# A change to a kernel

A Trainium2 kernel in raw Bass. Each change is traced through the code before it is run; then its result is given, and at the end why.

## The inputs

From the reference program:

~~~python
D_MODEL = 1024
BATCH = 1
SEQ = 512
DEPTH = 1
MEM_LEN = 256
POOL_WINDOWS = (2, 4, 8, 16)
POOL_GROUPS = 4
POOL_GROUP_DIM = D_MODEL // 8
POOL_DIM = POOL_GROUPS * POOL_GROUP_DIM
MLA_HEADS = 8
QK_NOPE_DIM = 128
QK_ROPE_DIM = 64
V_HEAD_DIM = 128
Q_LORA_RANK = 384
KV_LORA_RANK = 256
MLA_V_DIM = MLA_HEADS * V_HEAD_DIM
ROPE_THETA = 10000.0
Q_BLOCK = 128
XATTN_HEADS = 4
XATTN_HEAD_DIM = 128
XATTN_DIM = XATTN_HEADS * XATTN_HEAD_DIM
N_BRANCHES = 3
IN_SPLIT_SIZES = (POOL_DIM, Q_LORA_RANK, KV_LORA_RANK, QK_ROPE_DIM, XATTN_DIM, N_BRANCHES * D_MODEL)
D_IN = sum(IN_SPLIT_SIZES)
N_GROUPS = 4
EXPERTS_PER_GROUP = 8
N_EXPERTS = N_GROUPS * EXPERTS_PER_GROUP
TOP_K = 2
D_EXPERT = D_MODEL // 4
MOE_BLOCK = 128
RMS_EPS = 1e-6
NEG_INF = -1e30
DEPTH_2 = 2
HEAD_DIM = 64
A_Q_HEADS = 8
A_KV_HEADS = 2
WINDOW = 128
B_HEADS = 8
WIN_ROWS = 8
WIN_COLS = 16
QCOLS = 16
KCOLS = QCOLS + WIN_COLS
C_Q_HEADS = 8
C_KV_HEADS = 2
A_Q = A_Q_HEADS * HEAD_DIM
BRANCH_WIDTH = A_Q
def setup_inputs(seed=0):
    out = dict(first_inputs(seed))
    for name, value in second_inputs(seed + 1).items():
        if name != "x":
            out[name + "_2"] = value
    return out
def setup_inputs(seed=0):
    import zlib
    import numpy as np
    out = dict(_drawn_inputs(seed))
    spreads = {}
    factors = {'gate_b': 3.481,
     'q_norm_g': 3.494,
     'mem_norm_g': 3.924,
     'b_router_group': 5.914,
     'b_router_expert': 4.364,
     'ffn1_norm_2': 4.73,
     'mix_norm_2': 8.0,
     'sink_a_2': 8.0,
     'rpb_b_2': 6.037,
     'qnorm_c_2': 8.0,
     'knorm_c_2': 8.0,
     'ffn2_norm_2': 4.974,
     'final_norm_2': 2.728}
    for name, (base, spread) in spreads.items():
        noise = np.random.default_rng([zlib.crc32(name.encode()), seed]).standard_normal(out[name].shape)
        drawn = base * np.exp(spread * noise) if base else spread * noise
        out[name] = __import__('jax').numpy.asarray(drawn.astype(out[name].dtype))
    for name, factor in factors.items():
        out[name] = (out[name] * factor).astype(out[name].dtype)
    return out
~~~

## The kernel

This version passes the check below. Parts that the changes do not touch are left out, as marked.

~~~python
import math
from contextlib import ExitStack, contextmanager
import numpy as np
import concourse.bass as bass
from concourse import mybir
F32 = mybir.dt.float32
F32R = mybir.dt.float32r
I32 = mybir.dt.int32
ALU = mybir.AluOpType
ACT = mybir.ActivationFunctionType
AX = mybir.AxisListType
P = 128
# ... lines 13 to 20 left out
N_ACC = 4
# ... lines 22 to 24 left out
WIN_COLS = 16
# ... lines 26 to 65 left out
class Tally:
# ... lines 67 to 70 left out
    def now(self, name):
        value = self.n.get(name, 0)
        for register, per in self.open:
            if per.get(name, 0):
                value = register * per[name] + value
        return value
    def next(self, name, k=1):
        self.n[name] = self.n.get(name, 0) + k
        return self.now(name)
    def half(self, name, plus):
        value = (self.n.get(name, 0) + plus) // 2
# ... lines 82 to 84 left out
    def acc(self, b=None):
        if b is None:
# ... lines 87 to 89 left out
    def loop(self, eng, times, first=0, **per):
        per = {(("acc", int(k[3:])) if k.startswith("acc") else k): v for k, v in per.items()}
        assert per["panel"] % 2 == 0, "a loop's body takes panels from both slots alike"
        before = dict(self.n)
# ... lines 94 to 98 left out
        did_all = {k: self.n.get(k, 0) - before.get(k, 0) for k in set(self.n) | set(before)}
        wrong = {k: did for k, did in did_all.items() if did not in (0, per.get(k, 0))}
        assert not wrong, f"the body of a loop counts {wrong}"
        for k, did in did_all.items():
            if did:
                self.n[k] = before.get(k, 0) + did * times
# ... lines 105 to 116 left out
PAIRED_LOOP = dict(panel=6, acc0=4, acc1=2, acc2=4, acc3=4, q=2, raw=2, tab0=2, tab1=2, p_max=20, p_scores=20,
                   p_turned=20, p_exp=20, p_copied=10, p_inverse=10, p_spread=4, parts=4)
# ... lines 119 to 121 left out
CLOSING_LOOP = dict(panel=6, acc0=4, acc1=2, acc2=2, acc3=4, q=2, raw=2, tab0=2, tab1=2, p_max=16, p_scores=16,
                    p_turned=16, p_exp=16, p_copied=8, p_inverse=8, p_spread=2, parts=2)
# ... lines 124 to 155 left out
def build(nc, mem, x, meta, positions, tables, g1, g2, tab, w8, w11, wexp, y, rows_in, rows_out):
# ... lines 157 to 161 left out
    with ctx:
        X = sb("X", [P, DC, L])
        at = nc.sbuf_base
        h_hi = sb("h_hi", [P, DC, L], F32R)
        e_h_hi = nc.alloc_sbuf_tensor_at("e_h_hi", [P, 2 * W_COLS], F32, offset=at)
        at = nc.sbuf_base
        h_lo = sb("h_lo", [P, DC, L], F32R)
        e_h_lo = nc.alloc_sbuf_tensor_at("e_h_lo", [P, 2 * W_COLS], F32, offset=at)
        at = nc.sbuf_base
        hid_hi = sb("hid_hi", [P, HID, L], F32R)
        e_hid_hi = nc.alloc_sbuf_tensor_at("e_hid_hi", [P, PARTS * W_COLS], F32, offset=at)
        at = nc.sbuf_base
# ... lines 174 to 177 left out
        at = nc.sbuf_base
        w_hi = sb("w_hi", [P, 2, WIDE * P], F32R)
        e_w_hi = nc.alloc_sbuf_tensor_at("e_w_hi", [P, W_COLS], F32, offset=at)
        at = nc.sbuf_base
# ... lines 182 to 203 left out
        ps = ctx.enter_context(nc.psum_tensor("ps", [P, 2 * N_ACC, BANK], F32))
# ... lines 205 to 229 left out
        hi_done = sem("hi_done")
        lo_done = sem("lo_done")
        acc_full = [sem(f"acc_full{i}") for i in range(N_ACC)]
# ... lines 233 to 269 left out
        e_in = [[sem(f"e_in{i}_{j}") for j in range(2 * PARTS)] for i in range(2)]
# ... lines 271 to 299 left out
        def grouped_pairs(kind, meta=True):
            windowed = kind == "a"
            pairs = []
            for j in range(4):
                for i in range(4):
# ... lines 305 to 307 left out
                    pairs.append(Pair(
# ... lines 309 to 312 left out
                        lambda h, bank, i=i: ps[rows_of_head(h), bank, P * i:P * (i + 1)],
# ... lines 314 to 318 left out
            last = 1 if windowed else 4
            n = P * last
            pairs.append(Pair(
                4 * META, lambda h: aux_flat[rows_of_head(h), META_QUERIES:META_QUERIES + P],
                [(lambda h, lo=META + P * k, hi=META + min(P * (k + 2), n): kb[rows_of_head(h), 0, lo:hi], P * k)
                 for k in range(0, last, 2)] + [(lambda h: kb[rows_of_head(h), 0, 0:META], n)],
                n + META, list(range(last)) + [META_TILE], lambda h, at: ps[rows_of_head(h), 2 * ACC_T + 1, at:at + 4 * META],
# ... lines 326 to 330 left out
        def blocked_pairs(meta=True):
            pairs = []
            for b in range(4):
                cols = slice(BLOCK_FROM[b], BLOCK_FROM[b] + KEY_COLS)
                table = lambda h, b=b: aux[:, h, TABLE_COLS * BLOCK_TYPE[b]:TABLE_COLS * (BLOCK_TYPE[b] + 1)]
                pairs.append(Pair(
# ... lines 337 to 340 left out
                    lambda h, bank, b=b: in_blocks(ps[rows_of_head(h), bank, :])[:, :, WIN_COLS * b:WIN_COLS * (b + 1)],
# ... lines 342 to 380 left out
            steps = []
            for half in range(2):
                for i in range(4):
                    n = P * (i + 1)
                    tok = slice(P * i, n)
                    steps.append(Step(
                        P, [(qb[:, half, tok], kb[:, half, 0:n], 0), (qb[:, 2 + half, tok], kr[:, 0:n], 0)], 0, n,
                        [P * j for j in range(i + 1)],
                        [(P * i, 0, P, [vb[:, half, j, :] for j in range(i + 1)], True, True)],
                        192 ** -0.5, "mask", masks[:, SEQ - n:SEQ], opens=i == 0, closes=i == 3, to=half))
            return steps
        def mem_steps():
            steps = []
            for hd in range(2):
                for i in range(4):
                    steps.append(Step(
                        P, [(qb[:, hd, P * i:P * (i + 1)], kb[:, hd, 0:MEM], 0)], 0, MEM, [0, P],
                        [(P * i, 0, P, [vb[:, hd, j, :] for j in range(2)], True, True)],
                        128 ** -0.5, opens=i == 0, closes=i == 3, to=hd))
            return steps
        def out_chunk(kind, base, s):
            where = {"mla": base * 2 + s.to, "mem": base * 2 + (MEM_O + s.to)}[kind]
            return slice(None), bass.ds(where, 1), slice(0, SEQ)
        def stretch(tile, at, n=E_COLS):
            dims = tile[:, :, :] if len(tile.shape) == 3 else tile[:, :, :, :]
            flat_ = dims.rearrange("p a b -> p (a b)") if len(tile.shape) == 3 else dims.rearrange("p a b c -> p (a b c)")
            return flat_[:, at:at + n]
        ident_r = stretch(hid_hi, PARTS * W_COLS, P)
        e_w = [[[tile[:, W_COLS * i:W_COLS * (i + 1)] for i in range(PARTS)] for tile in (e_hid_hi, e_hid_lo)],
               [[stretch(merged, 0, W_COLS), stretch(merged, W_COLS, W_COLS), e_h_hi[:, 0:W_COLS]],
                [e_h_lo[:, 0:W_COLS], e_h_lo[:, W_COLS:2 * W_COLS], e_h_hi[:, W_COLS:2 * W_COLS]]]]
        o_w = [e_w_hi[:, 0:W_COLS], e_w_lo[:, 0:W_COLS]]
        x_rows = [stretch(qb, 0), stretch(qb, E_COLS)]
        y_rows = [stretch(kb, 0), stretch(vb, 0)]
        h_rows = x_rows + y_rows
        x_cols = [stretch(aux, 0), p_all[:, 0:E_COLS], s_all[:, 0:E_COLS]]
        picked = [[stretch(merged, E_COLS * i) for i in range(4)], x_rows + x_cols[0:2]]
        indices = flat(cs[:, :, :]).bitcast(I32)
        row_index, weight_index = indices[:, 0:2 * STEPS], indices[:, 2 * STEPS:2 * STEPS + PARTS * OVERFLOW]
        at_column = stretch(aux, 0).rearrange("p (a c) -> p a c", a=8)
        past = p_all[:, 512:512 + 8 * (STEPS + 1)].rearrange("p (a n) -> p a n", a=8)
        in_step = p_all[:, 768:768 + 8 * STEPS].rearrange("p (a n) -> p a n", a=8)
        at_step = p_all[:, 1024:1024 + 16 * STEPS].rearrange("p (a n) -> p a n", a=8)
        e_act = [t32[:, i, 0:2 * P] for i in range(2)]
        a_cols = [t32[:, 2, 2 * P * i:2 * P * (i + 1)] for i in range(2)]
        o_act, o_cols = (t32[:, i, 2 * P:4 * P] for i in range(2))
        def place(n):
            return 3 * (n // 2) + 2 * (n % 2)
        def o_place(m):
            return 3 * m + 1
        def out_place(n):
            return place(n) - (n == BASE_STEPS - 1)
        def o_out_place(m):
            return o_place(m) + (m == OVERFLOW // 2 - 1)
        def e_used(n, i):
            return (up_used, 2 * n + i + 1) if i < 2 else (down_used, out_place(n) + 1)
        token_root = s_all[:, 440:444]
        logits_turned = p_all[0:N_GROUPS + EXPERTS, 0:SEQ]
        last_root = qb[:, 3, 0:SEQ]
        joint_sum = qb[:, 2, 0:SEQ]
        joint_gain, joint_weight = s_all[:, 448:448 + DC], sinks[:, 0:DC]
        def last_squares(c):
            return merged[:, c, :] if c else kb[:, 0, :]
        def squares_of(c):
            return s_sb[:, 2 * (c % 2), 0:L]
        block = ctx.enter_context(nc.Block())
        @block.tensor
        def _(pe):
            T = Tally()
            def halves(n):
                return [(0, 0, HALF), (1, HALF, HALF)] if n == L else [(0, 0, n)]
            def panel():
                slot = T.n.get("panel", 0) % 2
                pe.wait_ge(lo_done, T.next("panel") + 2)
                return slot
            def take(b=None):
                b, k = T.acc(b)
                pe.wait_ge(acc_free[b], k)
                return b
            def w(slot, j, n=P):
# ... lines 461 to 466 stand in the diff
                    if ready is not None:
                        pe.wait_ge(ready[0], ready[1] + k + 1)
                    for i, (u, v) in enumerate(((wh, ah), (wh, al), (wl, ah))):
                        for bank, at, m in halves(n):
                            ins = pe.matmul(ps[:, 2 * b + bank, 0:m], u, v[:, at:at + m],
                                            start=(k == 0 and i == 0), stop=(k == last and i == 2))
                ins.then_inc(acc_full[b], 1)
            def turn_values(vT, tiles, b=None):
                pe.wait_ge(raw_q, T.next("raw"))
                b = take(b)
                for t, (at, _) in enumerate(tiles):
                    ins = pe.transpose(ps[:, 2 * b + t // 4, P * (t % 4):P * (t % 4 + 1)], vT[:, at:at + P], ident)
                ins.then_inc(acc_full[b], 1)
            def h(k, n, at=0):
                return pair(h_hi, h_lo, k, n, at)
            def h_all(n, at=0):
                return [h(k, n, at) for k in range(DC)]
            def norm_sum(n, src=None):
                pe.wait_ge(sums_ready, T.next("sums"))
                b = take()
                src = merged[:, 0, :] if src is None else src
                for bank, at, m in halves(n):
                    ins = pe.matmul(ps[:, 2 * b + bank, 0:m], ones, src[:, at:at + m], start=True, stop=True)
                ins.then_inc(acc_full[b], 1)
            def small(lhs, rhs, n, b=None):
                pe.wait_ge(raw_q, T.next("raw"))
                b = take(b)
                for bank, at, m in halves(n):
# ... lines 495 to 500 stand in the diff
                pe.wait_ge(q_ready, T.next("q"))
                def scores(t):
                    s, b = steps[t], take(t % 2)
                    out = acc_flat(b)
                    last_of = {col: i for i, (_, _, col) in enumerate(s.scores)}
                    seen = set()
                    for i, (lhs, rhs, col) in enumerate(s.scores):
                        ins = pe.matmul(out[0:s.M, col:col + rhs.shape[-1]], lhs, rhs,
                                        start=col not in seen, stop=last_of[col] == i)
                        seen.add(col)
                    ins.then_inc(acc_full[b], 1)
                def turn(t):
                    s = steps[t]
                    pe.wait_ge(probs_ready, T.next("probs"))
                    take(ACC_T)
                    out = acc_flat(ACC_T)
                    for m, col in enumerate(s.turns):
                        ins = pe.transpose(out[:, P * m:P * (m + 1)], s_sb[:, t % (AHEAD + 1), col:col + P], ident)
                    ins.then_inc(acc_full[ACC_T], 1)
                def sum_values(t):
                    s = steps[t]
                    pe.wait_ge(acc_free[ACC_T], turned[t] + 1)
                    if s.opens:
                        take(ACC_O)
                    out = acc_flat(ACC_O)
                    for col, row, n, tiles, starts, stops in s.values:
                        for m, v in enumerate(tiles):
                            ins = pe.matmul(out[:, col:col + n], v, pT[:, t % 2, m, row:row + n],
                                            start=starts and m == 0, stop=stops and m == len(tiles) - 1)
                    if s.closes:
                        ins.then_inc(acc_full[ACC_O], 1)
                turned = {}
                for t in range(AHEAD):
                    scores(t)
                for t in range(len(steps)):
                    if t + AHEAD < len(steps):
                        scores(t + AHEAD)
                    turn(t)
                    turned[t] = T.now(("acc", ACC_T))
                    if t:
                        sum_values(t - 1)
                sum_values(len(steps) - 1)
            def paired_attention(pairs, shape, begun=None):
                scored, turned, exped = T.now("p_max"), T.now("p_turned"), T.now("p_exp")
                copied, inverted = T.now("p_copied"), T.now("p_inverse")
                for b in (0, 1, ACC_T):
                    pe.wait_ge(acc_free[b], T.now(("acc", b)) + 1)
                def scores(t):
                    s = pairs[t]
                    if shape.wide and t:
                        pe.wait_ge(p_max, scored + 2 * t)
                    elif t > 1:
                        pe.wait_ge(p_max, scored + 2 * (t - 1))
                    for k, (keys, col) in enumerate(s.keys):
                        for h in range(2):
                            rhs = keys(h)
                            n = rhs.shape[-1] if len(rhs.shape) == 2 else rhs.shape[-1] * rhs.shape[-2]
                            ins = pe.matmul(scores_of(shape, t, h)[:, col:col + n], s.query(h), rhs,
                                            start=True, stop=True)
                            if k == len(s.keys) - 1:
                                ins.then_inc(p_scores, 1)
                def turn(t, h):
                    s = pairs[t]
                    pe.wait_ge(p_exp, exped + 2 * t + h + 1)
                    if shape.wide and h:
                        pe.wait_ge(p_copied[0], copied + t + 1)
                    elif t:
                        pe.wait_ge(p_copied[1 if shape.wide else h], copied + t)
                    for m in range(len(s.tiles)):
                        ins = pe.transpose(turned_of(shape, h)[:, P * m:P * (m + 1)],
                                           slot_of(shape, t, h)[:, P * m:P * (m + 1)], ident)
                    ins.then_inc(p_turned, 1)
                def values(t):
                    s = pairs[t]
                    for h in range(2):
                        pe.wait_ge(p_copied[h], copied + t + 1)
                    if s.to == "meta":
                        take(ACC_T)
                        result, spread_to = 2 * P, 3 * P
                    else:
                        if s.opens:
                            take(ACC_O)
                        result, spread_to = 2 * ACC_O, 2 * ACC_O + 1
                    last = len(s.tiles) - 1
                    for m, tile in enumerate(s.tiles):
                        for h in range(2):
                            pe.matmul(s.out(h, result), vb_flat[:, P * tile + 64 * h:P * tile + 64 * h + 64],
                                      p_tiles(shape, t, h)[:, P * m:P * m + s.M], start=m == 0, stop=m == last)
# ... lines 589 to 592 left out
                    if s.closes:
                        ins.then_inc(acc_full[ACC_T if s.to == "meta" else ACC_O], 1)
                scores(0)
                if begun is not None:
                    begun()
                for t in range(len(pairs)):
                    if t + 1 < len(pairs):
                        if begun is not None and pairs[t + 1].late:
                            pe.wait_ge(q_ready, T.now("q") + 1)
                        scores(t + 1)
                    if begun is not None and t == 0:
# ... lines 604 to 613 left out
                T.next("parts", sum(s.closes for s in pairs))
                if begun is not None:
                    T.next("q")
            def merge(n, o_at, deep, written=None, at=0):
                chunks = 2 * BRANCH_CHUNKS if deep else BRANCH_CHUNKS
                acts = [pair(hid_hi, hid_lo, o_at + k, n, at) for k in range(chunks)]
                written = written or (acc_free[ACC_O], T.now(("acc", ACC_O)) + 1)
                with T.loop(pe, 2, **(MERGE8 if deep else MERGE4)):
                    for two in range(2):
                        if deep:
                            for one in range(2):
                                linear(n, h_all(n))
                                pe.wait_ge(*written)
                                linear(n, acts)
                        else:
# ... lines 629 to 631 left out
                            slot = panel()
                            for one in range(2):
                                product(take(), n, [w(slot, 4 * one + k) for k in range(4)], acts)
            def out_proj(n):
                ready = (merged_ready, T.now("merged"))
                T.next("merged", DC)
                for d in range(DC):
                    ready = ready if d == 0 else None
                    linear(n, [pair(hid_hi, hid_lo, k, n) for k in range(DC)], ready)
# ... lines 641 to 644 left out
            for first, n, of in ((0, SEQ, x_squares), (DC, MEM, mem_squares)):
                b = take()
# ... lines 647 to 649 left out
                ins.then_inc(acc_full[b], 1)
# ... lines 651 to 676 left out
            with T.loop(pe, MLA_PAIRS, **MLA_LOOP):
                slot = panel()
                product(take(), SEQ, [w(slot, k) for k in range(3)], cq)
                slot = panel()
                for half in range(2):
                    product(take(), SEQ, [w(slot, 3 * half + k) for k in range(3)], cq)
                small(table("rot64"), t32[:, 2, 0:SEQ], SEQ)
                for one in range(2):
                    slot = panel()
                    for half in range(2):
                        product(take(), SEQ, [w(slot, 2 * half + k) for k in range(2)], ckv)
# ... lines 688 to 696 left out
            slot = panel()
            for g in range(4):
                b = take()
                product(b, SEQ, [w(slot, g)], [pair(hid_hi, hid_lo, O4 + g, SEQ)])
# ... lines 701 to 703 left out
            ready = normed()
            slot = panel()
            b = take()
            n = N_GROUPS + EXPERTS
            for k in range(DC):
                pe.wait_ge(ready[0], ready[1] + (k + 1))
                wh, wl = w(slot, k, n)
                ah, al = h(k, SEQ)
                for i, (u, v) in enumerate(((wh, ah), (wh, al), (wl, ah))):
                    ins = pe.matmul(ps[0:n, 2 * b, :], u, v, start=(k == 0 and i == 0), stop=(k == DC - 1 and i == 2))
            ins.then_inc(acc_full[b], 1)
            pe.wait_ge(sums_ready, T.next("sums"))
            b_sums = take()
            for u in range(4):
                ins = pe.matmul(ps[:, 2 * b_sums, u:u + 1], merged[:, 0, P * u:P * (u + 1)], ones[:, 0:1], start=True, stop=True)
            ins.then_inc(acc_full[b_sums], 1)
            pe.wait_ge(acc_free[b], T.n[("acc", b)] + 1)
            b = take()
            for t in range(4):
                ins = pe.transpose(ps[:, 2 * b, n * t:n * (t + 1)], logits_turned[:, P * t:P * (t + 1)], ident[0:n, 0:n])
            ins.then_inc(acc_full[b], 1)
            pe.wait_ge(ident_ready, 1)
            for t in range(4):
                take(t)
# ... lines 728 to 731 left out
                ins.then_inc(acc_full[t], 1)
            pe.wait_ge(counts_ready, 1)
            pe.wait_ge(route_in, 16)
            b = take()
# ... lines 736 to 742 left out
            ins.then_inc(acc_full[b], 1)
            pe.wait_ge(counts_ready, 2)
            b = take()
            for a in range(8):
                ins = pe.matmul(ps[:, 2 * b, 0:2 * STEPS], at_column[:, a, :], at_step[:, a, :], start=a == 0, stop=a == 7)
            ins.then_inc(acc_full[b], 1)
# ... lines 749 to 755 left out
            def up_half(to, i, x_at, weights):
                for k in range(4 * i, 4 * i + 4):
                    cols = slice(BANK * (k % 4), BANK * (k % 4 + 1))
                    for e in range(2):
                        ins = pe.matmul(ps[CAP * e:CAP * (e + 1), to, :], x_at[:, P * k + CAP * e:P * k + CAP * (e + 1)],
                                        weights[e][:, cols], start=k == 0, stop=k == DC - 1)
                return ins
            def down_rows(a_at, weights):
                for f in range(2):
                    for half in range(2):
                        for e in range(2):
                            at = E_COLS * f + BANK * half
                            ins = pe.matmul(ps[CAP * e:CAP * (e + 1), 4 + half, :], a_at[:, P * f + CAP * e:P * f + CAP * (e + 1)],
                                            weights[e][:, at:at + BANK], start=f == 0, stop=f == 1)
# ... lines 770 to 843 left out
            for b in range(N_ACC):
                take(b)
            for t in range(4):
                pe.wait_ge(summed, t + 1)
                for c in range(DC):
                    ins = pe.transpose(ps[:, c, P * t:P * (t + 1)], picked[0][t][:, P * c:P * (c + 1)], ident)
                    if t == 3 and c % 2:
                        ins.then_inc(acc_full[c // 2], 1)
            b = take()
# ... lines 853 to 860 left out
            ins.then_inc(acc_full[b], 1)
            pe.wait_ge(joint_ready, 1)
            b = take()
            pe.matmul(ps[:, 2 * b, :], ones, joint_sum, start=True, stop=True).then_inc(acc_full[b], 1)
            def ffn(n=L):
                ready = normed()
                for g in range(GROUPS):
# ... lines 868 to 873 left out
                    linear(n, h_all(n), ready if g == 0 else None)
# ... lines 875 to 883 left out
                    def down(ready=None):
                        linear(n, [pair(hid_hi, hid_lo, k, n) for k in range(UNITS)], ready)
# ... lines 886 to 890 left out
            def mixer(n, at):
                meta = n == L
                ready = normed()
                tiles = token_tiles(True)
                for kind in "abc":
                    rot = table("rot64")
                    if kind == "b":
                        with T.loop(pe, 2, **(PAIRED_LOOP if meta else CLOSING_LOOP)):
                            for c in range(2):
# ... lines 900 to 902 left out
                                b = take()
# ... lines 904 to 906 left out
                                ins.then_inc(acc_full[b], 1)
                                b = take(0)
                                pe.transpose(ps[:, 2 * b, 0:P], t32[:, 0, 0:P], ident).then_inc(acc_full[b], 1)
# ... lines 910 to 912 left out
                    else:
                        def head_sums():
                            pe.wait_ge(squares, T.next("squares"))
                            b = take()
                            for bank, at, m in halves(L):
                                ins = pe.matmul(ps[:, 2 * b + bank, 0:m], pairs, squares_of(0)[:, at:at + m],
                                                start=True, stop=True)
                            ins.then_inc(acc_full[b], 1)
                        def query_sums(j):
                            pe.wait_ge(squares, T.next("squares"))
                            b = take()
# ... lines 924 to 930 left out
                            ins.then_inc(acc_full[b], 1)
                        linear(L, h_all(L), ready if kind == "a" else None)
# ... lines 933 to 951 left out
                    merge(n, O4, False, (parts_ready, T.now("parts")), at)
# ... lines 953 to 964 left out
        def _(act):
            T = Tally()
            def split(m, count, width=PANEL):
                slot = m % 2
                act.wait_ge(raw_in[slot], 16 * count + 16)
                act.activation(w_hi[:, slot, 0:width * P], raw[:, slot, 0:width * P], ACT.Copy).then_inc(hi_done, 1)
            def full(b=None):
                b, k = T.acc(b)
                act.wait_ge(acc_full[b], k)
# ... lines 974 to 981 left out
            def norm(n, n_squares=0, src=None, of=D, to_h=False, to=None):
# ... lines 983 to 987 left out
                root(b, as_acc(t32[:, 1, 0:n], n) if to is None else to, n, of)
# ... lines 989 to 992 left out
            def attention(steps, kind, base=0):
                def exps(t):
# ... lines 995 to 999 left out
                    out = s_sb[0:s.M, at, s.lo:s.hi + (s.sink is not None)]
# ... lines 1001 to 1026 left out
            def paired_attention(pairs, shape):
                base, turned = T.now("p_max"), T.now("p_turned")
                def exp(t, h):
# ... lines 1030 to 1032 left out
                    out = slot_of(shape, t, h)[0:s.M, 0:s.n + (s.sink is not None)]
# ... lines 1034 to 1061 left out
            def merge(n, deep, branch=None):
                with T.loop(act, 2, **(MERGE8 if deep else MERGE4)) as i:
                    def gate(d, use):
# ... lines 1065 to 1067 left out
                        if branch is None:
# ... lines 1069 to 1085 left out
            def several(n, then=PANEL):
                for _ in range(n):
# ... lines 1088 to 1126 left out
            with T.loop(act, MLA_PAIRS, **MLA_LOOP) as g:
# ... lines 1128 to 1131 left out
                for _ in range(2):
                    full()
                    last_of_panel()
                for _ in range(2):
# ... lines 1136 to 1322 left out
        def _(ve):
            T = Tally()
            def full(b=None):
                b, k = T.acc(b)
                ve.wait_ge(acc_full[b], k)
# ... lines 1328 to 1361 left out
            def norm_of_summed(n, src, gain, write, layer=None):
                ve.drain().then_inc(sums_ready, 1)
                if layer is not None:
                    ve.wait_ge(layer_in, layer)
                norm_tail(n, src, gain, DC, write)
            def sum_squares(total, tmp, parts):
                ve.tensor_tensor(total, parts[0], parts[0], ALU.mult)
                for part in parts[1:]:
# ... lines 1370 to 1403 left out
            def meta_values(b, bank):
                return ve.tensor_copy(vb_flat[0:META, P * META_TILE:P * (META_TILE + 1)], ps[0:META, 2 * b + bank, 0:P])
# ... lines 1406 to 1415 left out
            def turn_sum(v, tmp, n, outs, cos=None, at=0):
                ve.tensor_tensor(v, v, cs[:, 0, at:at + n] if cos is None else cos, ALU.mult)
# ... lines 1418 to 1420 left out
            low, high = slice(0, 64), slice(64, 128)
# ... lines 1422 to 1468 left out
            def paired_attention(pairs, shape, where, begun=None, later=None):
                scored, turned, exped, kept = T.now("p_scores"), T.now("p_turned"), T.now("p_exp"), T.now("p_spread")
                def first(t, h):
# ... lines 1472 to 1484 left out
                    if s.sink is not None:
# ... lines 1486 to 1520 left out
                if begun is not None:
                    begun()
                for t in range(len(pairs)):
# ... lines 1524 to 1532 left out
                    if later is not None and t == 1:
# ... lines 1534 to 1541 left out
                last = len(pairs) - 1
                if pairs[last - 1].closes:
                    finish(last - 1)
                    settle()
                weigh_out(last)
                finish(last)
# ... lines 1548 to 1597 left out
            def route():
# ... lines 1599 to 1670 left out
                for slot, one in enumerate((one_1, one_2)):
                    for j in range(N_GROUPS):
                        at = picks[:, per * EXPERTS * slot:per * EXPERTS * (slot + 1)]\
# ... lines 1674 to 1852 left out
            with T.loop(ve, MLA_PAIRS, **MLA_LOOP) as g:
# ... lines 1854 to 1856 left out
                rotated(t32[:, 2, 0:SEQ], s_sb[:, 1, 0:SEQ], SEQ,
                       [(low, qb[low, 2, 0:SEQ]), (high, qb[high, 3, 0:SEQ])])
# ... lines 1859 to 2195 left out
        def _(pool):
            T = Tally()
            pool.sem_inc(lo_done, 2)
            for tile in (e_w_hi, e_w_lo):
                pool.memset(tile[:, PANEL * P:WIDE * P], 0.0)
            def low_part(width):
                m = T.n.get("panel", 0)
                slot = m % 2
                pool.wait_ge(hi_done, T.next("panel"))
                cols = slice(0, width * P)
                pool.tensor_tensor(w_lo[:, slot, cols], raw[:, slot, cols], w_hi[:, slot, cols].bitcast(F32),
                                   ALU.subtract).then_inc(lo_done, 1)
# ... lines 2208 to 2273 left out
        def _(sp):
# ... lines 2275 to 2280 left out
            def load(width):
                m = T.n.get("panel", 0)
                sp.wait_ge(lo_done, T.next("panel"))
# ... lines 2284 to 2321 left out
            for t in range(4):
                for slot in range(2):
                    at = SEQ * slot + P * t
                    sp.dma_start(picked[slot][t], rows_out[at:at + P, :]).then_inc(picked_in[t], 16)
# ... lines 2326 to 2345 left out
    at = 0
# ... lines 2347 to 2352 left out
def constant_tables():
    t = np.zeros((P, N_COLUMNS), np.float32)
    def put(name, a):
        at, n = COLUMNS[name]
# ... lines 2357 to 2377 left out
    slot, tile = np.arange(8)[None, :] // 4, np.arange(8)[None, :] % 4
    put("ids", np.concatenate([SEQ * slot + P * tile + p[:, None], P * tile + p[:, None]], axis=1) - NONE)
# ... lines 2380 to 2382 left out
    after = np.where(p[None, :] <= p[:, None], 0, NEG)
    put("causal", np.concatenate([np.zeros((P, SEQ - P)), after], axis=1))
    before = np.where(p[None, :] >= p[:, None], 0, NEG)
# ... lines 2386 to 2400 left out
def weight_stream(a):
# ... lines 2402 to 2455 left out
    for l in range(LAYERS):
# ... lines 2457 to 2463 left out
        at = {"a": 0, "b": 768, "c": 2304}
        gates = 3072
        for n, kind in enumerate("abc"):
# ... lines 2467 to 2492 left out
def laid_out(a):
# ... lines 2494 to 2500 left out
    for b in (0, 1, 3):
        row, col, key_row, key_col = (v.reshape([-1 if i == at else 1 for at in range(4)]) for i, v in enumerate((
# ... lines 2503 to 2506 left out
        at = np.where(seen, (2 * WIN_COLS - 1) * (key_row - row + 7) + off, 15 * (2 * WIN_COLS - 1))
        at = np.broadcast_to(at, (8, WIN_COLS, 8, KEY_COLS)).reshape(P, BLOCK_KEYS)
# ... lines 2509 to 2544 left out
~~~

## The check

Each version is built for the chip and then run in the instruction-level simulator with its race detector on. The run must end, and the outputs must be finite and agree with the reference within bounds. A version can fail by a data race, a semaphore race, a deadlock, NaN or inf, wrong values, a read of memory that it has not written, or a refusal by the build. The simulator fills memory that was never written with NaN and refuses most reads of bytes that still belong to an earlier tile.

## Change 1, to the kernel above

~~~diff
--- before.py
+++ after.py
@@ -461,6 +461,17 @@
                 return w_hi[:, slot, j * n:(j + 1) * n], w_lo[:, slot, j * n:(j + 1) * n]
             def pair(hi, lo, j, n, at=0):
                 return hi[:, j, at:at + n], lo[:, j, at:at + n]
+            def high_then_low(b, n, weights, acts, low):
+                last = len(weights) - 1
+                for k, ((wh, _), parts) in enumerate(zip(weights, acts)):
+                    for i, v in enumerate(parts):
+                        for bank, at, m in halves(n):
+                            pe.matmul(ps[:, 2 * b + bank, 0:m], wh, v[:, at:at + m], start=(k == 0 and i == 0), stop=False)
+                pe.wait_ge(lo_done, low)
+                for k, ((_, wl), (ah, _)) in enumerate(zip(weights, acts)):
+                    for bank, at, m in halves(n):
+                        ins = pe.matmul(ps[:, 2 * b + bank, 0:m], wl, ah[:, at:at + m], start=False, stop=k == last)
+                ins.then_inc(acc_full[b], 1)
             def product(b, n, weights, acts, ready=None):
                 last = len(weights) - 1
                 for k, ((wh, wl), (ah, al)) in enumerate(zip(weights, acts)):
@@ -495,6 +506,12 @@
                     ins = pe.matmul(ps[:, 2 * b + bank, 0:m], lhs, rhs[:, at:at + m], start=True, stop=True)
                 ins.then_inc(acc_full[b], 1)
             def linear(n, acts, ready=None):
+                if ready is None:
+                    slot = T.n.get("panel", 0) % 2
+                    panel_of = T.next("panel")
+                    pe.wait_ge(hi_done, panel_of)
+                    high_then_low(take(), n, [w(slot, k) for k in range(len(acts))], acts, panel_of + 2)
+                    return
                 slot = panel()
                 product(take(), n, [w(slot, k) for k in range(len(acts))], acts, ready)
             def attention(steps):
~~~

### Trace

1. The diff, hunk by hunk.
 - Hunk 1 adds `high_then_low(b, n, weights, acts, low)` on the tensor queue. It reads `w_hi`, `w_lo` and the two parts of each activation, writes `ps[:, 2*b+bank, 0:m]`, waits on `lo_done` in the middle and increments `acc_full[b]` at the end.
 - Hunk 2 changes `linear`. With `ready is None` it takes its slot, counts a panel, waits `hi_done >= panel_of`, takes an accumulator and calls the helper with `panel_of + 2`. With a `ready` it keeps `panel()` and `product`.

2. The values of the new waits. `panel()` is `slot = T.n.get("panel", 0) % 2`, then `pe.wait_ge(lo_done, T.next("panel") + 2)`. The new code takes the slot before `T.next`, likewise. For panel index m, `T.next` gives m+1.
 - Pool starts with `pool.sem_inc(lo_done, 2)` and adds 1 per `low_part`, so the low part of panel m is complete at `lo_done` = m+3 = `panel_of + 2`.
 - The scalar engine adds 1 to `hi_done` per `split`, so the high part of panel m is complete at m+1 = `panel_of`. Pool waits on the same value: `pool.wait_ge(hi_done, T.next("panel"))`.
 - Trips: m=0 gives slot 0, hi 1, lo 3. m=1 gives slot 1, hi 2, lo 4. m=40 gives slot 0, hi 41, lo 43. No off-by-one appears.

3. Inside a loop, `now` returns `register * per[name] + value`. Does `panel_of + 2` stay valid, and may the expression be used twice? `panel()` already adds 2 to such a value. `paired_attention` holds `scored = T.now("p_max")` inside `PAIRED_LOOP` and reuses it with several offsets. In `PAIRED_LOOP`, trip i at local panel j waits for 6·i plus the base. `panel` is 6, even, so the Python slot is right on both trips. The branch calls `T.next("panel")` once, as `panel()` did, so the assertion on the loop's counts sees the same numbers. That closes.

4. Who writes `w_hi` before the early read? `act.activation(w_hi[:, slot, 0:width * P], ...).then_inc(hi_done, 1)`. The increment is attached to the engine instruction, which the Trainium skill's PSUM page says fires on completion. The PE's high phase reads columns `j*P` up to the number of activations, inside the panel that was split. Pool's start-up `memset` of `e_w_hi` covers columns from `PANEL * P` in slot 0. Could the early read overlap it unordered? The first panels of the kernel are taken through `panel()` by product code, and a `lo_done` wait for a count above 2 follows Pool's `low_part`, which waits in Pool's own stream. A later `linear` comes after those. `linear` reads only the chunks it has activations for. No unordered access is visible there.

5. Pool reads `w_hi[slot]` for the subtraction while the PE reads the same bytes in the high phase. Both are reads in SBUF, so no hazard arises. Pool writes `w_lo[slot]` in that window. Does the high phase touch `w_lo`? It destructures `((wh, _), parts)` and passes only `wh` as the stationary operand. `wl` appears only after `pe.wait_ge(lo_done, low)`. The TensorE page of the Trainium skill says LDWEIGHTS can be pulled ahead of in-flight matmuls. The wait stands between them on the sequencer, which reads in order, so the `wl` load is not in the engine queue before it.

6. Slot reuse. Could panel m+2 overwrite what panel m still needs?
 - Raw: `sp.wait_ge(lo_done, T.next("panel"))` for panel m+2 waits m+3, the low part of m done. Unchanged.
 - `w_hi`: the split of m+2 waits on `raw_in`, so it follows Pool's subtraction for m. It must also follow the PE's last read. The visible pattern is `full()` then `last_of_panel()`, resting on `acc_full`. The helper attaches `acc_full[b]` to its final matmul, the k=last, last-bank low product. Matmuls complete in program order by the same TensorE page, so all earlier reads of `wh` and `wl` are finished too.
 - `w_lo`: Pool's write for m+2 follows `hi_done` m+3, which follows that split. Ordering is kept.

7. PSUM and accumulation. For n=L, `halves` yields banks 0 and 1 of pair b. At k=0, i=0 each bank gets `start=True` once. Later high matmuls have `start=False`, and the low ones too, with `stop` only at k=last. With 8 chunks there are 16 high matmuls and 8 low ones per bank, the same 24 products as `product`: wh·ah, wh·al, wl·ah. Is any other group opened in those banks in between? Nothing is issued between the phases except the wait, and `take()` has made the pair ours before the first matmul. Only the fp32 summation order differs, which is rounding.

8. Activations. Formerly the `lo_done` wait preceded all reads, so any compute Pool did before `low_part` was ordered too. Does a `ready=None` caller depend on it? In `out_proj`, d=0 uses `ready`, which waits for every chunk, and later d reuse the same data. In `merge`, `pe.wait_ge(*written)` stands before `linear(n, acts)`. In `ffn` and `mixer`, the first `linear` has `ready`. `down()` without `ready` and the rest of Pool's body are left out. The printed Pool lines write only `w_lo` and the start-up tails, not `h` or `hid`. Nothing printed breaks.

9. Deadlock. The PE now waits `hi_done`, `acc_free[b]`, then `lo_done`, where it waited `lo_done`, then `acc_free[b]`. No PE increment lies between the old waits, so swapping them withholds nothing. The matmuls in the middle post nothing. `low_part` waits only for `hi_done`, already reached. No cycle forms.

10. Semaphore race and legality. `hi_done` is raised by one engine, once per panel, and shows no clear. `lo_done` is raised by Pool alone. Here the waits on thresholds of these two rising counts, each with one incrementing queue, are unambiguous. Operands are the same views, with the same F32R dtypes and widths as in `product`. `ins` is bound in the low loop. `zip` and the tuple unpacking fit lists of pairs.

11. Weighing: every check closes. The riskiest new access is the early read of `w_hi[:, slot]` before Pool has finished the panel, closed by `act.activation(...).then_inc(hi_done, 1)` with `pe.wait_ge(hi_done, panel_of)`. The remaining doubt is in left-out Pool lines on which a caller might have leaned. The forecast is a pass.

Verdict before the run: it passes the check (chance of passing: 88 in 100).

### Result

The version passed the check. It also gave the right result on a Trainium2 chip.

## Why change 1 passed

A near version deadlocked:

~~~text
DeadlockException: Deadlock detected!
simulate(): machine quiescent with 7 timeline(s) still parked — deadlock:
  Core 0: PE waits for ACT, ACT waits for PE.
  The program has branches, so an instruction said to be still to come may never run.
  Core 0: PE is stuck at I-25994 (FusedRegOps, just before kernel.py:469): hi_done (Sem111) is 4 and must be >= 5. ACT I-16328 (Activation, kernel.py:987) adds 1 on each pass of its loop, and ACT is stuck in that loop at I-26050; 265 more instructions would add to it.
[cut]
~~~

From that version to this one:

~~~diff
--- before.py
+++ after.py
@@ -509,7 +509,7 @@
                 if ready is None:
                     slot = T.n.get("panel", 0) % 2
-                    panel_of = T.next("panel") + 2
+                    panel_of = T.next("panel")
                     pe.wait_ge(hi_done, panel_of)
-                    high_then_low(take(), n, [w(slot, k) for k in range(len(acts))], acts, panel_of)
+                    high_then_low(take(), n, [w(slot, k) for k in range(len(acts))], acts, panel_of + 2)
                     return
                 slot = panel()
~~~

The easiest place to break is the relation between the two counts. For panel m, `T.next("panel")` gives m+1. The split of panel m leaves `hi_done` at m+1, while `low_part` leaves `lo_done` at m+3, because Pool begins with `pool.sem_inc(lo_done, 2)`. So `pe.wait_ge(hi_done, panel_of)` covers the high reads, and `panel_of + 2`, waited for before the first `wl` matmul, covers the low ones.

The near version put the 2 into `panel_of` and waited for that value on `hi_done` too. Its message shows `hi_done` at 4 with 5 required: T.next was 3, so panel 2 waited for the split of panel 4. Panels 2 and 4 share slot 0. PE must finish panel 2 before that slot can be split again; ACT waits for PE, likely on `acc_full`, though the message does not name that wait. The count rule comes from the code, the cycle from the message.

Slot reuse stays safe because `ins.then_inc(acc_full[b], 1)` sits on the last low matmul, and the Trainium skill's TensorE page says matmuls complete in program order. The sum holds the same three products per chunk, with one `start=True` per bank.

The trace in hindsight. The forecast was right. Step 2 decided it: m+1 for `hi_done` and m+3 for `lo_done` follow from the code. The near run bears out the first, since a wait for m+3 on `hi_done` could not be met; it never tests the second. Step 4's "The first panels of the kernel are taken through `panel()` by product code" rested on left-out lines; the near message shows that panel 2, the third, already goes through the new branch, so at most panels 0 and 1 precede it. Step 6 rested partly on the left-out body of `last_of_panel`, and step 8 on left-out Pool lines. The result settles these doubts for this version: no race was reported on `w_hi`, `w_lo` or the activations, and the chip run gave the right result.

To carry over. When one wait is split into waits on two producers' counters, derive each threshold from that counter's own starting value and increments. An offset that belongs to one, here the initial 2 of `lo_done`, can make the other wait for a later panel whose buffer is still in use.
